# A change to a kernel

A Trainium2 kernel in raw Bass. Each change is traced through the code before it is run; then its result is given, and at the end why.

## The inputs

From the reference program:

~~~python
D_MODEL = 1024
BATCH = 1
SEQ = 256
DEPTH = 2
CHUNK = 64
Q_BLOCK = 128
EPS = 1e-6
MASK_VALUE = -1e30
TINY = 1e-30
H_A = 4
DK_A = D_MODEL // 16
DV_A = 2 * DK_A
ROT_DIM = DK_A // 4
ROPE_THETA = 500000.0
H_B = 4
DK_B = D_MODEL // 16
DV_B = D_MODEL // 16
C_WIDTH = D_MODEL // 4
CONV_WIDTH = 3
D_MIX = H_A * DV_A + H_B * DV_B + C_WIDTH
SPLIT_SIZES = (H_A * 2 * DK_A, H_A * 2 * DK_A, H_A * DV_A,
               H_B * DK_B, H_B * DK_B, H_B * DV_B, H_B * DV_B,
               C_WIDTH, C_WIDTH, C_WIDTH)
D_IN = H_A * (4 * DK_A + DV_A) + H_B * (2 * DK_B + 2 * DV_B) + 3 * C_WIDTH
N_GROUPS = 4
EXPERTS_PER_GROUP = 8
N_EXPERTS = N_GROUPS * EXPERTS_PER_GROUP
TOP_K_INNER = 2
D_EXPERT = D_MODEL // 2
MOE_BLOCK = 256
kernel_name = "hymba_style_hybrid_diffattn_hgrn2_shortconv_hmoe"
_drawn_inputs = setup_inputs
def setup_inputs(seed: int = 0) -> dict:
    key = jax.random.key(seed)
    ks = jax.random.split(key, 24)
    f32 = jnp.float32
    def nrm(k, shape, scale):
        return jax.random.normal(k, shape, f32) * scale
    def gain(k, shape):
        return 1.0 + 0.02 * jax.random.normal(k, shape, f32)
    x = jax.random.normal(ks[0], (BATCH, SEQ, D_MODEL), f32)
    offsets = jax.random.randint(ks[1], (BATCH, 1), 0, 64, dtype=jnp.int32) * CHUNK
    positions = (offsets + jnp.arange(SEQ, dtype=jnp.int32)[None, :]).astype(jnp.int32)
    return {
        "x": x,
        "positions": positions,
        "norm_mix_g": gain(ks[2], (DEPTH, D_MODEL)),
        "w_in": nrm(ks[3], (DEPTH, D_MODEL, D_IN), D_MODEL ** -0.5),
        "attn_q_norm_g": gain(ks[4], (DEPTH, DK_A)),
        "attn_k_norm_g": gain(ks[5], (DEPTH, DK_A)),
        "lambda_q1": nrm(ks[6], (DEPTH, DK_A), 0.1),
        "lambda_k1": nrm(ks[7], (DEPTH, DK_A), 0.1),
        "lambda_q2": nrm(ks[8], (DEPTH, DK_A), 0.1),
        "lambda_k2": nrm(ks[9], (DEPTH, DK_A), 0.1),
        "attn_subln_g": gain(ks[10], (DEPTH, DV_A)),
        "hgrn_lower_bounds": nrm(ks[11], (DEPTH, H_B * DK_B), 0.5),
        "hgrn_norm_g": gain(ks[12], (DEPTH, DV_B)),
        "conv_w": nrm(ks[13], (DEPTH, CONV_WIDTH, C_WIDTH), CONV_WIDTH ** -0.5),
        "w_out": nrm(ks[14], (DEPTH, D_MIX, D_MODEL), D_MIX ** -0.5),
        "norm_ffn_g": gain(ks[15], (DEPTH, D_MODEL)),
        "router_group_w": nrm(ks[16], (DEPTH, D_MODEL, N_GROUPS), D_MODEL ** -0.5),
        "router_group_b": nrm(ks[17], (DEPTH, N_GROUPS), 0.01),
        "router_expert_w": nrm(ks[18], (DEPTH, D_MODEL, N_EXPERTS), D_MODEL ** -0.5),
        "router_expert_b": nrm(ks[19], (DEPTH, N_EXPERTS), 0.01),
        "expert_w_gate": nrm(ks[20], (DEPTH, N_EXPERTS, D_MODEL, D_EXPERT), D_MODEL ** -0.5),
        "expert_w_up": nrm(ks[21], (DEPTH, N_EXPERTS, D_MODEL, D_EXPERT), D_MODEL ** -0.5),
        "expert_w_down": nrm(ks[22], (DEPTH, N_EXPERTS, D_EXPERT, D_MODEL), D_EXPERT ** -0.5),
    }
def setup_inputs(seed=0):
    import zlib
    import numpy as np
    out = dict(_drawn_inputs(seed))
    spreads = {}
    factors = {'attn_k_norm_g': 2.931,
     'hgrn_lower_bounds': 2.819,
     'hgrn_norm_g': 4.457,
     'router_group_b': 14.993,
     'router_expert_b': 10.726,
     'lambda_q2': 3.245,
     'attn_subln_g': 3.07,
     'norm_ffn_g': 3.719}
    for name, (base, spread) in spreads.items():
        noise = np.random.default_rng([zlib.crc32(name.encode()), seed]).standard_normal(out[name].shape)
        drawn = base * np.exp(spread * noise) if base else spread * noise
        out[name] = __import__('jax').numpy.asarray(drawn.astype(out[name].dtype))
    for name, factor in factors.items():
        out[name] = (out[name] * factor).astype(out[name].dtype)
    return out
~~~

## The kernel

This version passes the check below. Parts that the changes do not touch are left out, as marked.

~~~python
import math
from contextlib import ExitStack
import numpy as np
import concourse.bass as bass
from concourse import mybir
F32 = mybir.dt.float32
I32 = mybir.dt.int32
U32 = mybir.dt.uint32
ALU = mybir.AluOpType
ACT = mybir.ActivationFunctionType
AX = mybir.AxisListType.X
ds = bass.ds
P = 128
# ... lines 14 to 23 left out
    def __init__(self, sem, per, credit=0):
        self.sem, self.per, self.credit = sem, per, credit
    def after(self, turn, n):
        return turn * self.per + (n + self.credit)
class Chain:
    def __init__(self, signal, turn):
        self.own, self.turn, self.sem, self.n = signal, turn, signal.sem, 0
# ... lines 31 to 37 left out
def hybrid_trunk(nc, a, out):
    DEPTH, D = a["norm_mix_g"].shape
    SEQ = a["x"].shape[1]
    D_IN = a["w_in"].shape[2]
    TI = SEQ // P
    KT = D // P
# ... lines 44 to 59 left out
    CAP = 32
    UG = 4
    GROUPS = NE // UG
    MAXX = SEQ * NK // CAP
# ... lines 64 to 66 left out
    SLOT = 4096
# ... lines 68 to 71 left out
    with ctx:
        def sb(name, shape, dt=F32):
            return ctx.enter_context(nc.sbuf_tensor(name, shape, dt))
        def sig(name, per, credit=0):
            return Signal(ctx.enter_context(nc.semaphore(name)), per, credit)
# ... lines 77 to 79 left out
        hT = sb("hT", [P, KT, SEQ])
        mixT = hT
        ident = sb("ident", [P, P])
        before = sb("before", [P, P])
# ... lines 84 to 128 left out
        ye = u[:, 4:6, :].rearrange("p a n -> p (a n)")
        ye_last = u[:, 10, 0:2 * P]
# ... lines 131 to 133 left out
        gatT = u[:, 7, TI * P:2 * TI * P]
        gtmp_first = u[:, 8, 0:TI * P].rearrange("p (i c) -> p i c", i=TI)
        spread, spreadT = gtmp, u[:, 7, 0:TI * P]
# ... lines 137 to 190 left out
        psum = ctx.enter_context(nc.psum_tensor("psum", [P, 8, 512], F32))
        bank = [psum[:, i, :] for i in range(8)]
# ... lines 193 to 209 left out
        FIRST = [(3, IN_ROWS, 5), (2, AHEAD, IN_MAPS), (0, 1, IN_WORK), (4, XTRA, ASIDE)]
        SECOND = [(2, 3, 5), SET_C, SET_B, SET_A]
        SECOND_ODD = [(3, 2, 5)] + SECOND[1:]
        LATER = [SET_B, SET_A, SET_B, SET_A]
        LAST = [SET_C, SET_B, SET_A, SET_C]
# ... lines 215 to 220 left out
        def slot(s):
            if s == IN_MAPS:
                return maps[:, :, :].rearrange("p m n -> p (m n)")
            if s == IN_WORK:
                return work[:, 0:8, :].rearrange("p m n -> p (m n)")
            return ring[:, s, :]
        def down_tiles(s):
            if s == ASIDE:
                early = hT[:, :, :].rearrange("p (j k) t -> p j (k t)", j=2)
                return [early[:, j, :] for j in range(2)] + [x[:, j, :] for j in range(2)]
            tiles = slot(s).rearrange("p (j n) -> p j n", j=4)
# ... lines 232 to 238 left out
        pos_in, rows_in, out_done = sig("pos_in", 0), sig("rows_in", 0), sig("out_done", 0)
# ... lines 240 to 243 left out
        gain_in, params_in, router_in = sig("gain_in", 0), sig("params_in", 0), sig("router_in", 0)
        ring_full = [sig(f"ring_full{s}", 16 * loads(s, NE - 1))
# ... lines 246 to 256 stand in the diff
        sums_ok, h_ok, ht_ps, ht_sb = sig("sums_ok", 4), sig("h_ok", 2), sig("ht_ps", 8), sig("ht_sb", 8)
        rstd_ok, row_ps, row_sb = sig("rstd_ok", 1), sig("row_ps", 1), sig("row_sb", 1)
# ... lines 259 to 278 left out
        class Experts:
            def __init__(self, t, full):
                self.dve = sig(t + "dve", DVE_G, 1)
                self.gat_ok = sig(t + "gat_ok", 1)
                self.sel_ok, self.gath_ps, self.xg_ok = sig(t + "sel_ok", 1), sig(t + "gath_ps", 2), sig(t + "xg_ok", 2)
# ... lines 284 to 290 stand in the diff
        extra = Experts("x_", xring_full)
        block = ctx.enter_context(nc.Block())
        IN_TURN = [(part, i) for i in range(UG) for part in ("up", "down")]
# ... lines 294 to 301 stand in the diff
            e.wait_ge(routed.sem, routed.after(l, 1))
            settle(e)
            count = e.value_load(xinfo[0:1, l:l + 1, 0:1], min_val=0, max_val=MAXX // UG)
            prior = e.value_load(xinfo[0:1, l:l + 1, 1:2], min_val=0, max_val=DEPTH * MAXX // UG)
            return count, prior
# ... lines 307 to 310 left out
        def stream_ready(e, l, i):
            if l == 0:
                e.wait_ge(x_in[i].sem, 16)
            else:
                e.wait_ge(taken_dve.sem, taken_dve.after(l - 1, i + 1))
                e.wait_ge(taken_act.sem, taken_act.after(l - 1, i + 1))
        def rows(name):
# ... lines 318 to 322 left out
        def _(e):
# ... lines 324 to 329 left out
            def first_section(l):
# ... lines 331 to 334 left out
                for n in range(4):
                    part = slice(2 * n, 2 * n + 2)
# ... lines 337 to 349 left out
            for n, name in enumerate(("lambda_q1", "lambda_k1", "lambda_q2", "lambda_k2")):
                e.dma_start(lamv[:, n, :, :], rows(name)).then_inc(params_in.sem, 16)
            for n, name in enumerate(("attn_q_norm_g", "attn_k_norm_g")):
                e.dma_start(qkg[:, n, :, :], rows(name)).then_inc(params_in.sem, 16)
            e.dma_start(subg[:, :, :], rows("attn_subln_g")).then_inc(params_in.sem, 16)
            e.dma_start(hng[:, :, :], rows("hgrn_norm_g")).then_inc(params_in.sem, 16)
# ... lines 356 to 362 left out
            for l in range(DEPTH):
                w_out = a["w_out"][l:l + 1].rearrange("l (k p) n -> p (l k) n", k=KT)
                def part(full, s, ex, n):
                    if n < 2:
                        src = a[("expert_w_gate", "expert_w_up")[n]][l:l + 1, ds(ex, 1)].rearrange("l e (p k) n -> p (l e k n)", k=KT)
                        e.dma_start(slot(s), src).then_inc(full[s].sem, 16)
                    else:
                        src = a["expert_w_down"][l:l + 1, ds(ex, 1)].rearrange("l e (p j) n -> p (l e j) n", p=P)
                        e.dma_start(slot(s).rearrange("p (j n) -> p j n", j=4), src).then_inc(full[s].sem, 16)
                def half_down(dst, s, ex, half):
                    src = a["expert_w_down"][l:l + 1, ds(ex, 1)].rearrange("l e (p j) n -> p (l e j) n", p=P)
                    e.dma_start(dst, src[:, 2 * half:2 * half + 2, :]).then_inc(ring_full[s].sem, 16)
                def unit(full, S, turn, i, ex, at=LATER, back=2):
                    sg, su, sd = placed(l, at[i])
# ... lines 377 to 379 left out
                    e.wait_ge(S.ye_ps.sem, S.ye_ps.after(turn, i + 1 - back))
                    part(full, sd, ex, 2)
                first = l * GROUPS
                if l:
# ... lines 384 to 386 left out
                    e.wait_ge(main.ye_ps.sem, main.ye_ps.after(first, -2))
# ... lines 388 to 391 left out
                if l:
                    e.wait_ge(main.ye_ps.sem, main.ye_ps.after(first, -1))
# ... lines 394 to 404 left out
                for n, name in enumerate(("cb", "bi1")):
# ... lines 406 to 428 left out
                part(ring_full, place(l, FIRST[2][0]), 2, 0)
                part(ring_full, place(l, FIRST[2][1]), 2, 1)
# ... lines 431 to 437 stand in the diff
                e.wait_ge(gate_read.sem, gate_read.after(l, 1))
                part(ring_full, gate_slot, 4, four.index(gate_slot))
                e.wait_ge(gate_read.sem, gate_read.after(l, 2))
                part(ring_full, place(l, FIRST[1][0]), 4, 1 - four.index(gate_slot))
                e.wait_ge(main.ye_ps.sem, main.ye_ps.after(first, 1))
# ... lines 443 to 447 left out
                e.wait_ge(main.ye_ps.sem, main.ye_ps.after(first, 3))
# ... lines 449 to 455 left out
                e.wait_ge(main.ye_ps.sem, main.ye_ps.after(first + 1, 1))
# ... lines 457 to 460 left out
                count, prior = extra_groups(e, l)
                with e.If(count > 0):
                    with e.Fori(0, count) as t:
                        e.wait_ge(main.scat_ps.sem, main.scat_ps.after(l * GROUPS + GROUPS - 1, 0))
# ... lines 465 to 471 stand in the diff
                    unit(ring_full, main, last, i, (GROUPS - 1) * UG + i, LAST, 3)
                sg, su, sd = placed(l, LAST[UG - 1])
# ... lines 474 to 476 left out
                for half in range(2):
                    c = slice(half * SLOT // 2, half * SLOT // 2 + SLOT // 2)
# ... lines 479 to 493 stand in the diff
                e.wait_ge(cols_sb.sem, cols_sb.after(l, 1))
# ... lines 495 to 533 left out
            def level_masks(e, c):
# ... lines 535 to 538 left out
                for n, B in enumerate(LEVELS[1:], 1):
                    nc.gpsimd.memset(second_blocks(n, B), 1.0).then_inc(c.step(), 1)
                e.wait_ge(c.sem, c.last())
                for n, B in enumerate(LEVELS[1:], 1):
# ... lines 543 to 546 left out
                for n, B in enumerate(LEVELS[1:], 1):
# ... lines 548 to 551 left out
            nc.gpsimd.memset(ident[:, :], 0.0).then_inc(made.step(), 1)
# ... lines 553 to 560 left out
            nc.gpsimd.affine_select(out=ident[:, :], in_=ident[:, :], compare_op=ALU.not_equal, fill=1.0,
# ... lines 562 to 566 left out
            nc.gpsimd.iota(thr_cap, [[CAP, SEQ // CAP - 1]], base=CAP, channel_multiplier=0, allow_small_or_imprecise_dtypes=True).then_inc(made.step(), 1)
# ... lines 568 to 586 left out
        def _(e):
            T = nc.tensor
            for S in (main, extra):
                e.sem_inc(S.gu_ps.sem, 2)
                e.sem_inc(S.ye_ps.sem, 2)
            e.wait_ge(const_ok.sem, ONES_MADE)
            for n in range(WARM_UP):
                T.matmul(bank[7][:, 0:P], ones[:, :], ones[:, :], start=True, stop=True)
            e.wait_ge(const_ok.sem, IDENT_MADE)
# ... lines 596 to 605 stand in the diff
                if spread_too:
                    for i in range(TI):
                        T.transpose(bank[7][:, i * P:i * P + P], spread[:, i, :], ident[:, :])
                for i in range(TI):
                    last = T.transpose(bank[7][:, (TI + i) * P:(TI + i) * P + P], gat[:, i, :], ident[:, :])
                last.then_inc(S.gat_ps.sem, 1)
            def gathered(S, turn):
                e.wait_ge(S.sel_ok.sem, S.sel_ok.after(turn, 1))
                for half in range(2):
                    for k in range(4):
                        for i in range(TI):
                            last = T.matmul(bank[GU_BANK[half]][:, k * P:k * P + P], h[:, i, 4 * half + k, :], sel[:, i, :],
                                            start=(i == 0), stop=(i == TI - 1))
                    last.then_inc(S.gath_ps.sem, 1)
            def last_experts(l, turn, slots, loaded):
# ... lines 621 to 630 left out
                sg, su, sd = slots[i]
                W = [slot(n).rearrange("p (k n) -> p k n", k=KT) for n in (sg, su)]
                def half_up(part, ks):
                    for k in ks:
                        for j in range(4):
                            last = T.matmul(bank[LAST_GU[part]][CAP * j:CAP * j + CAP, 0:P],
# ... lines 637 to 649 stand in the diff
                    return last
                e.wait_ge(ring_full[sg].sem, loaded(sg, i))
# ... lines 652 to 682 stand in the diff
                    expert_units(S, turn, order[0:2], slots, loaded, True)
                    gate_transposes(S, turn)
                    expert_units(S, turn, order[2:], slots, loaded, True)
                else:
                    gate_transposes(S, turn)
                    expert_units(S, turn, order, slots, loaded)
# ... lines 689 to 698 stand in the diff
                    if part == "up":
                        e.wait_ge(S.full[sg].sem, loaded(sg, i))
                        e.wait_ge(S.full[su].sem, loaded(su, i))
                        if first_group and i < 2:
                            halves = [[slot(s)[:, k * 512:k * 512 + 512] for k in range(KT)] if s != IN_ROWS else up_rows for s in (sg, su)]
                            for part in range(2):
                                for k in range(KT):
                                    if i == 0 and part == 0 and k % 4 == 0:
                                        e.wait_ge(S.xg_ok.sem, S.xg_ok.after(turn, 1 + k // 4))
                                    for j in range(4):
                                        last = T.matmul(bank[GU_BANK[i]][CAP * j:CAP * j + CAP, P * part:P * part + P],
                                                        xg[:, k, CAP * i:CAP * i + CAP], halves[part][k][:, P * j:P * j + P],
# ... lines 711 to 714 left out
                        for k in range(KT):
                            if i == 0 and k % 4 == 0:
                                e.wait_ge(S.xg_ok.sem, S.xg_ok.after(turn, 1 + k // 4))
                            for j in range(4):
                                last = T.matmul(bank[GU_BANK[i % 2]][CAP * j:CAP * j + CAP, 0:2 * P], xg[:, k, CAP * i:CAP * i + CAP],
# ... lines 720 to 726 left out
                    e.wait_ge(S.full[sd].sem, loaded(sd, i))
                    if sd == ASIDE:
                        e.wait_ge(S.full[IN_HT].sem, loaded(IN_HT, i))
                    down = down_tiles(sd)
                    for j in range(4):
                        for q in range(4):
                            last = T.matmul(bank[5][CAP * q:CAP * q + CAP, 0:2 * P], actT[i % 2][:, CAP * j:CAP * j + CAP],
                                            down[j][:, 2 * P * q:2 * P * q + 2 * P], start=(j == 0), stop=(j == 3))
                    last.then_inc(S.ye_ps.sem, 1)
            for l in range(DEPTH):
                stream_ready(e, l, 0)
# ... lines 738 to 743 left out
                def project_rows(W, name):
                    i = int(name[2])
                    for k in range(KT):
                        last = T.matmul(bank[PROJ_BANK[name]][:, :], hT[:, k, i * P:i * P + P], W[:, k, :],
                                        start=(k == 0), stop=(k == KT - 1))
                    last.then_inc(proj_ps.sem, 1)
                def project_columns(W, name, pair):
                    for c in range(2):
                        for k in range(KT):
                            c0 = pair * 256 + c * P
                            last = T.matmul(bank[PROJ_BANK[name]][:, c * SEQ:c * SEQ + SEQ], W[:, k, c0:c0 + P], hT[:, k, :],
# ... lines 755 to 841 left out
                if l == 0:
                    e.wait_ge(rows_in.sem, 32)
                    T.transpose(bank[0][:, 0:DEPTH * 8], prow, ident[0:DEPTH * 8, 0:DEPTH * 8]).then_inc(pro_pe.sem, 1)
# ... lines 845 to 905 left out
                for i in range(TI):
                    for hd in range(HB):
                        pair, hh, o = hd // 2, hd % 2, (i * HB + hd) * DB
                        last = T.matmul(bank[OB_BANK][:, o:o + DB], sT[:, hh, pair * TI + i, :],
                                        bib[:, i, hd * DB:hd * DB + DB], start=True, stop=(i == 0))
                        if i:
                            last = T.matmul(bank[OB_BANK][:, o:o + DB], far[:, hh, pair, :],
# ... lines 913 to 921 left out
                for i in range(TI):
                    for c in range(2):
                        last = T.transpose(bank[OBT_BANK][:, (c * TI + i) * P:(c * TI + i) * P + P],
                                           ob[:, i * 256 + c * P:i * 256 + c * P + P], ident[:, :])
# ... lines 926 to 928 left out
                project_out(0, (4, 5), final=True)
                oa_transposes(1)
                project_out(1, (4, 5))
                def router_logits(i):
                    if i == 0:
                        e.wait_ge(router_in.sem, 16 * (1 + 4 * DEPTH))
                    for k in range(KT):
                        if k % 4 == 0:
                            e.wait_ge(ht_sb.sem, ht_sb.after(l, 5 + 2 * i + k // 4))
                        last = T.matmul(bank[4][:, i * 64:i * 64 + NE + NG], hT[:, k, i * P:i * P + P], wr[:, l, k, :],
                                        start=(k == 0), stop=(k == KT - 1))
                    if i == TI - 1:
# ... lines 941 to 956 stand in the diff
                T.matmul(bank[7][:, 0:NE], ones[:, :], picks[:, 0, :], start=True, stop=False)
                T.matmul(bank[7][:, 0:NE], ones[:, :], picks[:, 1, :], start=False, stop=True).then_inc(count_ps.sem, 1)
                e.wait_ge(h_ok.sem, h_ok.after(l, 1))
                keep_warm(2, 6)
                first, second, later, final = ([placed(l, slots) for slots in group] for group in (FIRST, SECOND_ODD if l % 2 else SECOND, LATER, LAST))
# ... lines 962 to 970 left out
                count, prior = extra_groups(e, l)
                with e.If(count > 0):
                    with e.Fori(0, count) as t:
                        e.wait_ge(main.scat_ps.sem, main.scat_ps.after(l * GROUPS + GROUPS - 1, 0))
                        experts(extra, prior + t, IN_TURN, later, lambda s, i: xring_full[s].after(prior + t, 16 * (i // 2 + 1)))
                last_experts(l, l * GROUPS + GROUPS - 1, final, unit_loaded(GROUPS - 1))
        @block.scalar
        def _(e):
            A = nc.scalar.activation
            def experts(S, turn, order):
# ... lines 981 to 983 left out
                A(gatT, bank[7][:, TI * P:2 * TI * P], ACT.Copy).then_inc(S.gat_sb.sem, 1)
                expert_units(S, turn, order[ahead:])
            def last_experts(l, turn):
                S, i = main, UG - 1
                e.wait_ge(S.gat_ps.sem, S.gat_ps.after(turn, 1))
                A(gat_both, bank[7][:, :], ACT.Copy).then_inc(S.gat_sb.sem, 1)
                expert_units(S, turn, LAST_TURN)
                e.wait_ge(gate_ps.sem, gate_ps.after(l, 1))
# ... lines 992 to 1000 stand in the diff
                        e.wait_ge(S.gu_ps.sem, S.gu_ps.after(turn, i + 1))
                        A(sil[i % 2], bank[GU_BANK[i % 2]][:, 0:P], ACT.Exp, scale=-1.0).then_inc(S.gu_exp.sem, 1)
                        continue
                    e.wait_ge(S.ye_ps.sem, S.ye_ps.after(turn, i + 1))
                    for q in range(2):
                        last = A(ye[CAP * i:CAP * i + CAP, 2 * P * q:2 * P * q + 2 * P], bank[5][CAP * q:CAP * q + CAP, 0:2 * P], ACT.Copy)
                    last.then_inc(S.ye_act.sem, 1)
            for l in range(DEPTH):
                def row_squares(n, i):
                    if n:
                        e.wait_ge(sums_ok.sem, sums_ok.after(l, n))
                    A(x_junk, x[:, i, :], ACT.Square, accum_out=ssq[:, i:i + 1]).then_inc(sums_ok.sem, 1)
                def copy_out(name):
                    e.wait_ge(proj_ps.sem, proj_ps.after(l, projected(name)))
                    dst, src = u[:, ROW_OF[name], :], bank[PROJ_BANK[name]][:, :]
                    if name in ("cb", "cc", "cx"):
                        A(dst, src, ACT.Copy).then_inc(proj_sb.sem, 1)
                    else:
                        i = int(name[2])
                        A(dst, src, ACT.Copy, scale=rstd[:, i:i + 1]).then_inc(proj_sb.sem, 1)
                def decays(n):
# ... lines 1022 to 1025 left out
                    if n == 8:
                        zv, dv, gv = (t.rearrange("p (h c t) -> p h c t", c=4, t=CHUNK) for t in (Z, hg[:, D_, :], hg[:, G_, :]))
                        A(zv[:, :, 0:2, :], dv[:, :, 0:2, :], ACT.Exp, scale=-1.0)
                        A(zv[:, :, 2, :], gv[:, :, 2, :], ACT.Exp)
                        A(zv[:, :, 3, :], dv[:, :, 3, :], ACT.Exp).then_inc(z_exp.sem, 1)
                        return
                    zv, dv, gv = (t.rearrange("p (b o t) -> p b o t", o=2, t=LEVELS[n]) for t in (Z, hg[:, D_, :], hg[:, G_, :]))
                    A(zv[:, :, 0, :], dv[:, :, 0, :], ACT.Exp, scale=-1.0)
                    A(zv[:, :, 1, :], (gv if LEVELS[n] == CHUNK else dv)[:, :, 1, :], ACT.Exp).then_inc(z_exp.sem, 1)
                def qk_squares(i):
# ... lines 1036 to 1038 left out
                    A(smf[:, 0:2 * 512].rearrange("p (j n) -> p j n", j=2), qk[:, :, i, :], ACT.Square).then_inc(qk_sq.sem, 1)
                def qkt_out(i):
                    for j in range(2):
                        e.wait_ge(qkt_ps.sem, qkt_ps.after(l, 2 * i + j + 1))
                        A(qkT[:, HA * j:HA * j + HA, i * P:i * P + P], bank[QKT_BANKS[i][j]][:, :].rearrange("p (h c) -> p h c", h=HA),
                          ACT.Copy).then_inc(qkt_sb.sem, 1)
                def softmax_exp(i):
# ... lines 1046 to 1049 left out
                    for m in range(HC):
                        at, o = (m // HA, m % HA * n) if i == 0 else (m // 2, m % 2 * n)
                        last = A(sm[:, m, 0:n], bank[SCORE_BANKS[i][at]][:, o:o + n], ACT.Exp, bias=negmax[:, i * HC + m:i * HC + m + 1],
                                 scale=DK ** -0.5, accum_out=denom[:, i * HC + m:i * HC + m + 1])
                    last.then_inc(exp_ok.sem, 1)
                def wt_out(n):
                    e.wait_ge(wt_ps.sem, wt_ps.after(l, n + 1))
                    A(wT[:, 4 * n:4 * n + 4, :], bank[WT_BANK[n]][:, :].rearrange("p (h c) -> p h c", h=4), ACT.Copy).then_inc(wt_sb.sem, 1)
# ... lines 1058 to 1069 left out
                A(rstd_row[:, :], bank[6][:, 0:SEQ], ACT.Copy).then_inc(row_sb.sem, 1)
                copy_out("aq0")
                copy_out("aq1")
                if l == 0:
                    e.wait_ge(pro_dve.sem, 1)
                    A(sinb[:, :, :], ang.rearrange("p (i n) -> p i n", i=TI), ACT.Sin)
                    A(cosb[:, :, :], angc.rearrange("p (i n) -> p i n", i=TI), ACT.Sin).then_inc(pro_act.sem, 1)
                    e.wait_ge(pro_dve.sem, 3)
                    A(lbt, lbt, ACT.Exp).then_inc(pro_act.sem, 1)
                e.wait_ge(cols_sb.sem, cols_sb.after(l, 1))
                A(hg[:, Z0_, :], bq, ACT.Exp, scale=-1.0).then_inc(hg_act.sem, 1)
                e.wait_ge(hg_dve.sem, hg_dve.after(l, 1))
                A(hg[:, Z0_ + 1, :], hg[:, D_, :], ACT.Exp, scale=-1.0).then_inc(hg_act.sem, 1)
# ... lines 1083 to 1087 left out
                A(hg[:, Z0_, :], hg[:, Z0_, :], ACT.Ln, scale=1.0 / LN_CUT).then_inc(hg_act.sem, 1)
                if l == 0:
                    e.wait_ge(lam_sum.sem, 1)
                    A(lam_e, lam_s, ACT.Exp).then_inc(lam_exp.sem, 1)
# ... lines 1092 to 1115 left out
                A(egate.rearrange("p (i n) -> p i n", i=TI), bib[:, :, HB * DB:2 * HB * DB], ACT.Exp, scale=-1.0).then_inc(gate_exp.sem, 1)
# ... lines 1117 to 1125 left out
                def oat_out(i):
                    e.wait_ge(oat_ps.sem, oat_ps.after(l, i + 1))
                    A(mixT[:, 0:4, i * P:i * P + P], bank[OAT_BANK[i]][:, :].rearrange("p (h c) -> p h c", h=4), ACT.Copy).then_inc(oat_sb.sem, 1)
# ... lines 1129 to 1135 left out
                A(mixT[:, 4:6, :], bank[OBT_BANK][:, :].rearrange("p (c t) -> p c t", c=2), ACT.Copy).then_inc(obt_sb.sem, 1)
                oat_out(1)
                for i in range(TI):
                    e.wait_ge(x_mixed.sem, x_mixed.after(l, 2 * i + 2))
                    row_squares(TI + i, i)
                    A(h[:, i, :, :], x[:, i, :].rearrange("p (c k) -> p k c", k=KT), ACT.Copy).then_inc(h_ok.sem, 1)
# ... lines 1142 to 1146 left out
                A(edif, edif, ACT.Exp).then_inc(exp_e.sem, 1)
# ... lines 1148 to 1150 left out
                count, prior = extra_groups(e, l)
                with e.If(count > 0):
                    with e.Fori(0, count) as t:
                        e.wait_ge(main.scat_ps.sem, main.scat_ps.after(l * GROUPS + GROUPS - 1, 0))
# ... lines 1155 to 1157 left out
        def _(e):
# ... lines 1159 to 1223 left out
            def last_experts(l, turn):
# ... lines 1225 to 1238 left out
                e.wait_ge(c.sem, c.last())
                V.transpose(actT[i % 2].rearrange("p (j c) -> p j c", j=4),
# ... lines 1241 to 1249 stand in the diff
                for i in range(TI):
                    TS(sel[:, i, :], iota[:, :], codes[:, i:i + 1], rstd[:, i:i + 1], ALU.is_equal, ALU.mult).then_inc(c.step(), 1)
# ... lines 1252 to 1263 left out
                if spread_too:
                    TT(gat, gat, other, ALU.add).then_inc(c.step(), 1)
                    e.wait_ge(c.sem, c.last())
                    for i in range(TI):
                        last = V.tensor_copy(spread[:, i, :].rearrange("p (q s) -> p q s", q=4),
                                             gat[:, i, CAP * (UG - 1):CAP * UG].unsqueeze(1).to_broadcast([P, 4, CAP]))
# ... lines 1270 to 1272 left out
                TS(codes, codes, -float(UG * CAP), None, ALU.add).then_inc(c.step(), 1)
                for half in range(2):
                    e.wait_ge(S.gath_ps.sem, S.gath_ps.after(turn, half + 1))
                    TT(xg[:, 4 * half:4 * half + 4, :], bank[GU_BANK[half]][:, :].rearrange("p (k c) -> p k c", k=4),
                       gffn[:, l, 4 * half:4 * half + 4].unsqueeze(2).to_broadcast([P, 4, P]), ALU.mult).then_inc(S.xg_ok.sem, 1)
                if meanwhile:
                    meanwhile()
            def expert_units(S, turn, order, c):
                for part, i in order:
# ... lines 1282 to 1295 left out
                    e.wait_ge(S.ye_ps.sem, S.ye_ps.after(turn, i + 1))
                    for q in range(2, 4):
                        last = V.tensor_copy(ye[CAP * i:CAP * i + CAP, 2 * P * q:2 * P * q + 2 * P], bank[5][CAP * q:CAP * q + CAP, 0:2 * P])
                    last.then_inc(S.ye_dve.sem, 1)
            for l in range(DEPTH):
                c = Chain(dve_m, l)
                def rsqrt(dst, sums, n, between=(), plus=None):
                    other = list(between)
                    m = sums.shape[1]
                    v, vh, w = rs_v[:, 0:m], rs_h[:, 0:m], rs_w[:, 0:m]
                    if plus:
                        STT(v, sums, 1.0 / n, plus[0], ALU.mult, ALU.add).then_inc(c.step(), 1)
                        STT(vh, sums, -0.5 / n, plus[1], ALU.mult, ALU.add).then_inc(c.step(), 1)
                    else:
                        TS(v, sums, 1.0 / n, EPS, ALU.mult, ALU.add).then_inc(c.step(), 1)
                        TS(vh, sums, -0.5 / n, -0.5 * EPS, ALU.mult, ALU.add).then_inc(c.step(), 1)
# ... lines 1312 to 1326 left out
                        STT(dst, w, 1.5, dst, ALU.add, ALU.mult).then_inc(c.step(), 1)
                    e.wait_ge(c.sem, c.last())
# ... lines 1329 to 1335 stand in the diff
                        e.wait_ge(const_ok.sem, IDENT_MADE)
                        e.wait_ge(gain_in.sem, 16)
# ... lines 1338 to 1341 left out
                    for i in range(TI):
                        last = TS(diag[:, i, :], ident[:, :], rstd[:, i:i + 1], None, ALU.mult)
# ... lines 1344 to 1350 left out
                def residual(i):
                    for half in range(2):
                        e.wait_ge(op_ps.sem, op_ps.after(l, 2 * i + half + 1))
                        xs = x[:, i, half * 512:half * 512 + 512]
                        TT(xs, bank[2 * i + half][:, :], xs, ALU.add).then_inc(x_mixed.sem, 1)
# ... lines 1356 to 1367 left out
                def hgrn_inputs():
# ... lines 1369 to 1387 left out
                    for p in range(HP):
                        s = slice(p * SEQ, p * SEQ + SEQ)
# ... lines 1390 to 1423 left out
                def scaled(n):
# ... lines 1425 to 1432 left out
                    for hh in range(2):
                        rows = slice(64 * hh, 64 * hh + 64)
# ... lines 1435 to 1635 left out
                STT(codes, eidf, float(CAP), rank4, ALU.mult, ALU.add).then_inc(c.step(), 1)
                TS(full4, rank4, float(CAP), NO_SLOT, ALU.is_ge, ALU.mult).then_inc(c.step(), 1)
# ... lines 1638 to 1652 left out
                def extra_units():
                    TS(full4, rank4, float(CAP), NO_SLOT, ALU.is_lt, ALU.mult).then_inc(c.step(), 1)
                    e.wait_ge(c.sem, c.last())
                    TT(over, counts.unsqueeze(2).to_broadcast([P, NE, SEQ // CAP - 1]),
                       thr_cap.unsqueeze(1).to_broadcast([P, NE, SEQ // CAP - 1]), ALU.is_gt).then_inc(c.step(), 1)
# ... lines 1658 to 1675 left out
                    TS(base4, base4, float(CAP), -float(CAP), ALU.mult, ALU.add).then_inc(c.step(), 1)
# ... lines 1677 to 1690 left out
                count, prior = extra_groups(e, l)
# ... lines 1692 to 1715 left out
~~~

## The check

Each version is built for the chip and then run in the instruction-level simulator with its race detector on. The run must end, and the outputs must be finite and agree with the reference within bounds. A version can fail by a data race, a semaphore race, a deadlock, NaN or inf, wrong values, a read of memory that it has not written, or a refusal by the build. The simulator fills memory that was never written with NaN and refuses most reads of bytes that still belong to an earlier tile.

## Change 1, to the kernel above

~~~diff
--- before.py
+++ after.py
@@ -246,11 +246,12 @@
                      for s in range(R + 7)]
         masks_again = sig("masks_again", MASKS)
         up_half = [sig(f"up_half{n}", 16) for n in range(2)]
-        down_half = [sig(f"down_half{n}", 16) for n in range(2)]
+        DOWN_PARTS = ((0, 1), (2,), (3,))
+        down_part = [sig(f"down_part{n}", 16) for n in range(len(DOWN_PARTS))]
         early_part = [sig(f"early_part{n}", 16) for n in range(3)]
         gate_read = sig("gate_read", 2)
-        seed_ps = sig("seed_ps", 4)
-        gate_ps, tail_half, tail_ps = sig("gate_ps", 1), sig("tail_half", 4), sig("tail_ps", TI)
+        seed_ps = sig("seed_ps", TI)
+        gate_ps, tail_ps = sig("gate_ps", 1), sig("tail_ps", 1)
         taken_dve, taken_act = sig("taken_dve", TI), sig("taken_act", TI)
         xring_full = [sig(f"xring_full{i}", 32) for i in range(R)]
         dve_m = sig("dve_m", DVE_M)
@@ -284,7 +285,7 @@
                 self.gat_ps, self.gat_sb = sig(t + "gat_ps", 1), sig(t + "gat_sb", 1)
                 self.gu_ps, self.gu_exp, self.act_ok = sig(t + "gu_ps", 4, 2), sig(t + "gu_exp", 4), sig(t + "act_ok", 4)
                 self.ye_ps, self.ye_act, self.ye_dve = sig(t + "ye_ps", 4, 2), sig(t + "ye_act", 4), sig(t + "ye_dve", 4)
-                self.scat_ps = sig(t + "scat_ps", 4)
+                self.scat_ps = sig(t + "scat_ps", TI)
                 self.full = full
         main = Experts("m_", ring_full)
         last_dve = sig("last_dve", DVE_LAST)
@@ -294,8 +295,11 @@
         OVERLAPPED = [("up", 0), ("up", 1), ("down", 0), ("up", 2), ("down", 1), ("up", 3), ("down", 2), ("down", 3)]
         LAST_TURN = [("up", 0), ("up", 1), ("down", 0), ("up", 2), ("down", 1), ("down", 2)]
         GU_BANK = (4, 6)
-        SUM_BANK = (0, 1, 2, 3)
+        QUARTERS = 4
+        HT_BANK = (5, 6, 2, 3, 0, 1, 2, 3)
         LAST_GU = (6, 7)
+        def sums(i, q):
+            return bank[q][:, i * 2 * P:i * 2 * P + 2 * P]
         def settle(e):
             e.sem_inc(settled.sem, 1)
         def extra_groups(e, l):
@@ -431,7 +435,7 @@
                 e.wait_ge(log_ps.sem, log_ps.after(l, 1))
                 half_down(hT[:, :, :].rearrange("p (j k) t -> p j (k t)", j=2), IN_HT, 3, 0)
                 e.wait_ge(h_ok.sem, h_ok.after(l, 2))
-                e.wait_ge(seed_ps.sem, seed_ps.after(l, 4))
+                e.wait_ge(seed_ps.sem, seed_ps.after(l, TI))
                 half_down(x[:, :, :], ASIDE, 3, 1)
                 four, five, six, seven = (placed(l, slots) for slots in (SECOND_ODD if l % 2 else SECOND))
                 gate_slot = place(l, FIRST[0][0])
@@ -465,7 +469,7 @@
                         for i in range(UG):
                             ex = e.value_load(xinfo[0:1, l:l + 1, ds(t * UG + (2 + i), 1)], min_val=0, max_val=NE - 1)
                             unit(xring_full, extra, prior + t, i, ex)
-                        e.wait_ge(extra.scat_ps.sem, extra.scat_ps.after(prior + t, 4))
+                        e.wait_ge(extra.scat_ps.sem, extra.scat_ps.after(prior + t, TI))
                         settle(e)
                 last = l * GROUPS + GROUPS - 1
                 for i in range(UG - 1):
@@ -479,15 +483,13 @@
                     e.dma_start(slot(su)[:, c], w_up[:, c]).then_inc(up_half[half].sem, 16)
                 e.wait_ge(main.ye_ps.sem, main.ye_ps.after(last, UG - 3))
                 w_down = a["expert_w_down"][l:l + 1, NE - 1:NE].rearrange("l e (p j) n -> p (l e j n)", p=P)
-                for half in range(2):
-                    c = slice(half * SLOT // 2, half * SLOT // 2 + SLOT // 2)
-                    e.dma_start(slot(sd)[:, c], w_down[:, c]).then_inc(down_half[half].sem, 16)
+                for n, js in enumerate(DOWN_PARTS):
+                    c = slice(js[0] * SLOT // 4, (js[-1] + 1) * SLOT // 4)
+                    e.dma_start(slot(sd)[:, c], w_down[:, c]).then_inc(down_part[n].sem, 16)
             for i in range(TI):
-                for half, taken in enumerate((taken_dve, taken_act)):
-                    c = slice(half * 512, half * 512 + 512)
-                    e.wait_ge(taken.sem, taken.after(DEPTH - 1, i + 1))
-                    e.dma_start(out[0][i * P:i * P + P, c], x[:, i, c]).then_inc(out_done.sem, 16)
-            e.wait_ge(out_done.sem, 16 * 2 * TI)
+                stream_ready(e, DEPTH, i)
+                e.dma_start(out[0][i * P:i * P + P], x[:, i, :]).then_inc(out_done.sem, 16)
+            e.wait_ge(out_done.sem, 16 * TI)
         @block.gpsimd
         def _(e):
             def cleared_buffers(e, l):
@@ -596,10 +598,10 @@
             def keep_warm(turns, b):
                 for n in range(turns):
                     T.matmul(bank[b][:, :], ident[:, :], h[:, 0, 0:4, :], start=True, stop=True)
-            def transposed_rows(i, rows):
+            def transposed_rows(n, rows):
                 for half in range(2):
                     for k in range(4):
-                        last = T.transpose(bank[2 * i + half][:, k * P:k * P + P], rows[:, 4 * half + k, :], ident[:, :])
+                        last = T.transpose(bank[HT_BANK[2 * n + half]][:, k * P:k * P + P], rows[:, 4 * half + k, :], ident[:, :])
                     last.then_inc(ht_ps.sem, 1)
             def gate_transposes(S, turn, spread_too=False):
                 e.wait_ge(S.gat_ok.sem, S.gat_ok.after(turn, 1))
@@ -637,13 +639,16 @@
                                             xg[:, k, CAP * i:CAP * i + CAP], W[part][:, k, P * j:P * j + P],
                                             start=(k == 0), stop=(k == KT - 1))
                     return last
-                def early_scatter(n):
+                def early_scatter(t, half):
                     early = CAP * (UG - 1)
-                    T.matmul(bank[SUM_BANK[n]][:, :], gatT[0:early, n // 2 * P:n // 2 * P + P], ye[0:early, n % 2 * 512:n % 2 * 512 + 512],
-                             start=False, stop=False).then_inc(S.scat_ps.sem, 1)
-                def half_down(half):
-                    e.wait_ge(down_half[half].sem, down_half[half].after(l, 16))
-                    for j in (2 * half, 2 * half + 1):
+                    for q in (2 * half, 2 * half + 1):
+                        last = T.matmul(sums(t, q), gatT[0:early, t * P:t * P + P], ye[0:early, q * 2 * P:q * 2 * P + 2 * P],
+                                        start=False, stop=False)
+                    if half:
+                        last.then_inc(S.scat_ps.sem, 1)
+                def part_down(n):
+                    e.wait_ge(down_part[n].sem, down_part[n].after(l, 16))
+                    for j in DOWN_PARTS[n]:
                         for q in range(4):
                             last = T.matmul(bank[5][CAP * q:CAP * q + CAP, 0:2 * P], actT[i % 2][:, CAP * j:CAP * j + CAP],
                                             down[j][:, 2 * P * q:2 * P * q + 2 * P], start=(j == 0), stop=(j == 3))
@@ -652,31 +657,26 @@
                 half_up(0, range(KT)).then_inc(gate_ps.sem, 1)
                 e.wait_ge(S.ye_act.sem, S.ye_act.after(turn, UG - 1))
                 e.wait_ge(S.ye_dve.sem, S.ye_dve.after(turn, UG - 1))
-                early_scatter(0)
+                early_scatter(0, 0)
                 e.wait_ge(up_half[0].sem, up_half[0].after(l, 16))
                 half_up(1, range(0, 4))
+                early_scatter(0, 1)
                 e.wait_ge(up_half[1].sem, up_half[1].after(l, 16))
                 half_up(1, range(4, KT)).then_inc(S.gu_ps.sem, 1)
-                early_scatter(1)
+                early_scatter(1, 0)
                 e.wait_ge(S.act_ok.sem, S.act_ok.after(turn, UG))
                 down = down_tiles(sd)
-                half_down(0)
-                early_scatter(2)
-                half_down(1).then_inc(S.ye_ps.sem, 1)
-                early_scatter(3)
+                part_down(0)
+                early_scatter(1, 1)
+                part_down(1)
+                part_down(2).then_inc(S.ye_ps.sem, 1)
                 e.wait_ge(S.ye_act.sem, S.ye_act.after(turn, UG))
                 e.wait_ge(S.ye_dve.sem, S.ye_dve.after(turn, UG))
-                def last_scatter(t, q, final):
-                    rows = slice(CAP * q, CAP * q + CAP)
-                    return T.matmul(bank[SUM_BANK[2 * t + q // 2]][:, q % 2 * 2 * P:q % 2 * 2 * P + 2 * P], spreadT[rows, t * P:t * P + P],
-                                    ye_last[rows, :], start=False, stop=final)
-                for t, q in ((0, 0), (0, 2), (1, 1), (1, 3)):
-                    last_scatter(t, q, False).then_inc(tail_half.sem, 1)
-                for n, (t, q) in enumerate(((0, 1), (0, 3), (1, 0), (1, 2))):
-                    e.wait_ge(tail_half.sem, tail_half.after(l, n + 1))
-                    last = last_scatter(t, q, True)
-                    if q in (2, 3):
-                        last.then_inc(tail_ps.sem, 1)
+                for t in range(TI):
+                    for q in range(QUARTERS):
+                        rows = slice(CAP * q, CAP * q + CAP)
+                        last = T.matmul(sums(t, q), spreadT[rows, t * P:t * P + P], ye_last[rows, :], start=False, stop=(t == TI - 1))
+                last.then_inc(tail_ps.sem, 1)
             def experts(S, turn, order, slots, loaded):
                 gathered(S, turn)
                 if order is OVERLAPPED:
@@ -689,10 +689,10 @@
                 e.wait_ge(S.gat_sb.sem, S.gat_sb.after(turn, 1))
                 e.wait_ge(S.ye_act.sem, S.ye_act.after(turn, 4))
                 e.wait_ge(S.ye_dve.sem, S.ye_dve.after(turn, 4))
-                for n in range(4):
-                    i, half = n // 2, n % 2
-                    T.matmul(bank[SUM_BANK[n]][:, :], gatT[:, i * P:i * P + P], ye[:, half * 512:half * 512 + 512],
-                             start=False, stop=False).then_inc(S.scat_ps.sem, 1)
+                for i in range(TI):
+                    for q in range(QUARTERS):
+                        last = T.matmul(sums(i, q), gatT[:, i * P:i * P + P], ye[:, q * 2 * P:q * 2 * P + 2 * P], start=False, stop=False)
+                    last.then_inc(S.scat_ps.sem, 1)
             def expert_units(S, turn, order, slots, loaded, first_group=False):
                 for part, i in order:
                     sg, su, sd = slots[i]
@@ -941,16 +941,19 @@
                         last.then_inc(log_ps.sem, 1)
                 def stream_rows(i):
                     e.wait_ge(x_mixed.sem, x_mixed.after(l, 2 * i + 2))
-                    transposed_rows(i, x[:, i, :].rearrange("p (c k) -> p k c", k=KT))
+                    transposed_rows(TI + i, x[:, i, :].rearrange("p (c k) -> p k c", k=KT))
                 stream_rows(0)
                 e.wait_ge(oat_sb.sem, oat_sb.after(l, 2))
                 project_out(1, (0, 1, 2, 3), final=True)
                 router_logits(0)
                 stream_rows(1)
                 router_logits(1)
-                for n in range(4):
-                    T.matmul(bank[SUM_BANK[n]][:, :], ident[:, :], x[:, n // 2, n % 2 * 512:n % 2 * 512 + 512],
-                             start=True, stop=False).then_inc(seed_ps.sem, 1)
+                def seed(i):
+                    for q in range(QUARTERS):
+                        last = T.matmul(sums(i, q), ident[:, :], x[:, i, q * 2 * P:q * 2 * P + 2 * P], start=(i == 0), stop=False)
+                    last.then_inc(seed_ps.sem, 1)
+                for i in range(TI):
+                    seed(i)
                 e.wait_ge(picks_ok.sem, picks_ok.after(l, 1))
                 T.matmul(bank[5][:, 0:TI * NE], before[:, :], picks[:, :, :], start=True, stop=False)
                 T.matmul(bank[5][:, NE:2 * NE], ones[:, :], picks[:, 0, :], start=False, stop=True).then_inc(rank_ps.sem, 1)
@@ -992,9 +995,10 @@
                 A(sil[i % 2], bank[LAST_GU[0]][:, 0:P], ACT.Exp, scale=-1.0).then_inc(S.gu_exp.sem, 1)
                 e.wait_ge(S.ye_ps.sem, S.ye_ps.after(turn, UG))
                 A(ye_last[0:P // 2, :], bank[5][0:P // 2, 0:2 * P], ACT.Copy).then_inc(S.ye_act.sem, 1)
+                e.wait_ge(tail_ps.sem, tail_ps.after(l, 1))
                 for t in range(TI):
-                    e.wait_ge(tail_ps.sem, tail_ps.after(l, t + 1))
-                    A(x[:, t, 512:1024], bank[SUM_BANK[2 * t + 1]][:, :], ACT.Copy).then_inc(taken_act.sem, 1)
+                    A(x[:, t, 512:1024].rearrange("p (q n) -> p q n", q=2), psum[:, 2:4, t * 2 * P:t * 2 * P + 2 * P],
+                      ACT.Copy).then_inc(taken_act.sem, 1)
             def expert_units(S, turn, order):
                 for part, i in order:
                     if part == "up":
@@ -1241,9 +1245,9 @@
                             actv[i % 2].rearrange("p (r j) -> p j r", j=4)).then_inc(S.act_ok.sem, 1)
                 e.wait_ge(S.ye_ps.sem, S.ye_ps.after(turn, UG))
                 V.tensor_copy(ye_last[P // 2:P, :], bank[5][P // 2:P, 0:2 * P]).then_inc(S.ye_dve.sem, 1)
+                e.wait_ge(tail_ps.sem, tail_ps.after(l, 1))
                 for t in range(TI):
-                    e.wait_ge(tail_ps.sem, tail_ps.after(l, t + 1))
-                    V.tensor_copy(x[:, t, 0:512], bank[SUM_BANK[2 * t]][:, :]).then_inc(taken_dve.sem, 1)
+                    V.tensor_copy(x[:, t, 0:512].rearrange("p (q n) -> p q n", q=2), psum[:, 0:2, t * 2 * P:t * 2 * P + 2 * P]).then_inc(taken_dve.sem, 1)
                 c.end()
             def gathered(S, turn, codes, l, c, meanwhile=None, prepare=None, spread_too=False):
                 other = gtmp_first if prepare else gtmp
@@ -1329,7 +1333,7 @@
                 def take_transposed(n, gain):
                     i, half = n % 4 // 2, n % 2
                     e.wait_ge(ht_ps.sem, ht_ps.after(l, n + 1))
-                    TT(hT[:, 4 * half:4 * half + 4, i * P:i * P + P], bank[n % 4][:, :].rearrange("p (k c) -> p k c", k=4),
+                    TT(hT[:, 4 * half:4 * half + 4, i * P:i * P + P], bank[HT_BANK[n]][:, :].rearrange("p (k c) -> p k c", k=4),
                        gain[:, l, 4 * half:4 * half + 4].unsqueeze(2).to_broadcast([P, 4, P]), ALU.mult).then_inc(ht_sb.sem, 1)
                 def mixer_norm():
                     if l == 0:
~~~

### Trace

1. The hunks, in order.
- Semaphores: `down_half` (2) becomes `down_part` (3); `seed_ps` per 4→TI; `tail_half` goes; `tail_ps` per TI→1.
- `scat_ps` per 4→TI.
- `SUM_BANK` becomes `sums(i, q)` = bank q, columns 256i to 256i+256; `HT_BANK` is added.
- Sync: waits `seed_ps` TI and `extra.scat_ps` TI; the last down load in three parts; one store per row tile.
- PE: `transposed_rows` banks; `early_scatter`, `part_down`, final scatter loop, group scatter, seeds.
- ACT and DVE: one `tail_ps` wait, then two-bank PSUM reads; `take_transposed` bank.

2. Semaphore budget. `down_part` adds one and `tail_half` removes one, so the count is unchanged. TI = 256 // 128 = 2.

3. `seed_ps`. `last.then_inc(seed_ps.sem, 1)` sits after the q loop in `seed(i)`: two increments a layer. Sync waits 2l+2. The last matmul's completion covers the earlier ones, since the Trainium skill's TensorE page states matmuls start and end in program order. `half_down(x[:, :, :], ...)` thus overwrites x only after all eight seeds read it.

4. `scat_ps`. A normal group increments once per i, twice in all. In the last group the calls are (0,0), (0,1), (1,0), (1,1), and `if half:` increments on two of them. So every turn gives 2, and layer 1's turn 4 starts at 8. The printed waits `main.scat_ps.after(l * GROUPS + GROUPS - 1, 0)` ask 6 for layer 0, which groups 0 to 2 give. `extra.scat_ps.after(prior + t, TI)` asks for both of its turn. Other waits on it, if any, are in left-out lines.

5. Seeds and written bits. `start=(i == 0)`: seed(0) with q = 0..3 clears and writes columns 0:256 of banks 0 to 3. Does seed(1), with start False, add to stale logits or transposes in columns 256:512? The PSUM page states that `first_mm` clears the bits of the whole 2 KiB bank on the written quadrants, and M is 128, so all four quadrants are cleared. seed(1) therefore overwrites 256:512. No other write to those banks stands between the two. A True start at i = 1 would instead have cleared tile 0's bits; the code avoids that. Later scatters use start False and add on set bits.

6. Are banks 0 to 3 free at seed(0), which now touches all four? `router_logits(1)` waits `ht_sb.after(l, 5 + 2 + 1)` = 8, so `take_transposed` 4 to 7 have read banks 0, 1, 2, 3. `residual` read its banks before `x_mixed` 4, awaited in `stream_rows(1)`. Closed.

7. `HT_BANK`. Router: `transposed_rows(TI + i, ...)` gives n = 2, 3, so entries 4..7 = banks 0,1,2,3; DVE reads `bank[HT_BANK[n]]`, n = 4..7. These are the old banks. The mixer call lies in left-out lines; with n = 0, 1 it writes 5,6,2,3, and `take_transposed` 0..3 reads 5,6,2,3, agreeing.

8. Bank 5 and 6 occupancy at layer 1. The PE has waited `ye_act` and `ye_dve` UG before the final scatter, so both bank-5 readers are done. Bank 6 held the gate product; its readers precede `act_ok`, awaited before `part_down(0)`. Free.

9. Layer 1's first transposes against the running evacuation. After `taken_* ` 3−2 = 1, tile 1 is still being read from columns 256:512 of all four banks. Would transposes of row 0 collide? They go to 5 and 6, not 0 and 1. Row 1 goes to 2 and 3, and `stream_ready(e, l, 1)` asks both taken counts to be 2, after which banks 0 to 3 are idle. The call for row 1 is in left-out lines.

10. Bank 6 is also read by `A(rstd_row[:, :], bank[6][:, 0:SEQ], ACT.Copy)`. Can that matmul overwrite transpose 1 before DVE takes it? The matmul needs `diag` from DVE. `mixer_norm` waits `gain_in`, which only the takes need, before the diag lines; the takes themselves are left out at 1338–1341. Nothing printed shows the reverse order. Row projections of tile 0 read all eight k of hT, so they too need the takes of banks 5 and 6.

11. Down load. Slices are 0:2048, 2048:3072, 3072:4096, for j = (0,1), (2,), (3,). `down_tiles` splits 4096 into four of 1024, so each part holds its tiles. Waits are 16l+16, one DMA per semaphore per layer. `return last` still follows, so `part_down(2).then_inc` fires after j = 3, q = 3. start is j 0 and stop j 3, unchanged.

12. `early_scatter(t, half)` covers q 0..3 for both t over four calls, K = 96, `ye[0:96, 256q:256q+256]`; ye rows 0:96 were awaited by `ye_act`/`ye_dve` UG−1. All eight regions are added once.

13. Final scatter, row tiles. q uses stationary rows 32q to 32q+32, a separate row tile, and the PSUM page warns that different row tiles may not write one bank together. Trips: (0,0)→bank 0 tile 0; (0,1)→bank 1 tile 1; (0,3)→bank 3 tile 3; (1,0)→bank 0 tile 0; (1,3)→bank 3 tile 3. Each bank sees one row tile, so removing `tail_half` takes no needed order away. The earlier K = 96 write `early_scatter(1, 1)` in banks 2 and 3 precedes the `ye_ps` increment, whose consumers are awaited through `ye_act`, so it has completed.

14. `tail_ps`: one increment a layer on (1,3), wait l+1; in-order matmul completion covers all eight. Columns 0:256 end with stop False, but the bank's later matmul carries stop True, and the PSUM page says `last_mm` has no observable effect.

15. Evacuation. ACT reads `psum[:, 2:4, 256t:256t+256]` to x columns 512:1024 viewed (2, 256): q 2 and 3 in order. DVE reads banks 0, 1 to columns 0:512. Disjoint banks, so no collision; the advanced page allows one instruction to read several PSUM banks, and both sides are fp32 with dim 0 the partition.

16. Output. `stream_ready(e, DEPTH, i)` takes the else branch: taken 2(DEPTH−1)+i+1 on both. Two stores of [128, 1024], 32 in total, matching `16 * TI`. The shared semaphore is awaited only at its full total.

17. Names: `sums` as a parameter of `rsqrt` shadows locally and harmlessly; PE's `half_down` has no printed caller left.

18. Weighing. No fault follows from the printed lines. The riskiest new access is seed(1) with start False on a shared bank, closed by `start=(i == 0)` and the bank-wide clear; next is the mixer's use of banks 5 and 6, whose neighbours are partly left out. The forecast is a pass.

Verdict before the run: it passes the check (chance of passing: 83 in 100).

### Result

The version passed the check. It also gave the right result on a Trainium2 chip.

## Why change 1 passed

A near version failed with a data race:

~~~text
PsumBankConflict: PSUM bank conflict (core 0): PE WRITE(psum) and the earlier DVE READ(psum) both use PSUM bank 0, partitions 0-31, and nothing orders them: the earlier instruction is DVE instruction #647 and engine PE is only synchronized with DVE instructions through #646.
Prior Instruction I-6289 : DVE TensorCopy out=[dt.float32@x_set+1024:[[2048, 128], [1, 512]]] in=[dt.float32@psum_set+256:[[4096, 128], [512, 2], [1, 256]]]  update:S[taken_dve]++1
[cut]
~~~

From that version to this one:

~~~diff
--- before.py
+++ after.py
@@ -297,4 +297,5 @@
         GU_BANK = (4, 6)
         QUARTERS = 4
+        HT_BANK = (5, 6, 2, 3, 0, 1, 2, 3)
         LAST_GU = (6, 7)
         def sums(i, q):
@@ -598,8 +599,8 @@
                 for n in range(turns):
                     T.matmul(bank[b][:, :], ident[:, :], h[:, 0, 0:4, :], start=True, stop=True)
-            def transposed_rows(i, rows):
+            def transposed_rows(n, rows):
                 for half in range(2):
                     for k in range(4):
-                        last = T.transpose(bank[2 * i + half][:, k * P:k * P + P], rows[:, 4 * half + k, :], ident[:, :])
+                        last = T.transpose(bank[HT_BANK[2 * n + half]][:, k * P:k * P + P], rows[:, 4 * half + k, :], ident[:, :])
                     last.then_inc(ht_ps.sem, 1)
             def gate_transposes(S, turn, spread_too=False):
@@ -941,5 +942,5 @@
                 def stream_rows(i):
                     e.wait_ge(x_mixed.sem, x_mixed.after(l, 2 * i + 2))
-                    transposed_rows(i, x[:, i, :].rearrange("p (c k) -> p k c", k=KT))
+                    transposed_rows(TI + i, x[:, i, :].rearrange("p (c k) -> p k c", k=KT))
                 stream_rows(0)
                 e.wait_ge(oat_sb.sem, oat_sb.after(l, 2))
@@ -1333,5 +1334,5 @@
                     i, half = n % 4 // 2, n % 2
                     e.wait_ge(ht_ps.sem, ht_ps.after(l, n + 1))
-                    TT(hT[:, 4 * half:4 * half + 4, i * P:i * P + P], bank[n % 4][:, :].rearrange("p (k c) -> p k c", k=4),
+                    TT(hT[:, 4 * half:4 * half + 4, i * P:i * P + P], bank[HT_BANK[n]][:, :].rearrange("p (k c) -> p k c", k=4),
                        gain[:, l, 4 * half:4 * half + 4].unsqueeze(2).to_broadcast([P, 4, P]), ALU.mult).then_inc(ht_sb.sem, 1)
                 def mixer_norm():
~~~

The riskiest point is the start of layer 1. `sums(i, q)` now puts both row tiles in every bank: tile 0 in columns 0:256 of banks 0 to 3, tile 1 in columns 256:512. The visible `stream_ready(e, l, 0)` waits for only one increment of each of `taken_dve` and `taken_act`. The copies of tile 1 may then still read all four banks.

The keeping line is `HT_BANK = (5, 6, 2, 3, 0, 1, 2, 3)`: the first row's transposes go to banks 5 and 6. The wait on both `ye_act` and `ye_dve` before the final scatter shows bank 5 drained, and `act_ok` does so for bank 6.

The near version wrote `bank[2 * i + half]`, so bank 0 came first. Its message names a DVE read at `psum_set+256`, writing `x_set+1024`: the tile 1 copy of banks 0 and 1. PE was synchronized only through DVE #646, likely the tile 0 copy.

In the passing kernel before the change, `SUM_BANK` gave tile 0 banks 0 and 1 and tile 1 banks 2 and 3, so one taken count freed what row 0 overwrote.

The rule, in the message and the Trainium skill's PSUM page, is conflict by bank and quadrant; disjoint columns do not help.

The trace in hindsight. The forecast was right. Step 9 decided it, naming the running evacuation of tile 1 and banks 5 and 6; step 18 nevertheless ranked the seeds as riskiest.

Step 4 is false. "layer 1's turn 4 starts at 8": `GROUPS = NE // UG` is 32 // 4 = 8, so layer 1 starts at turn 8, with `scat_ps` at 16. "asks 6 for layer 0, which groups 0 to 2 give": the wait is on turn 7 and asks 14, given by groups 0 to 6. The conclusion stands.

Steps 7, 9 and 10 rested partly on left-out lines: the mixer's `transposed_rows` calls and the order of takes before the diag matmul. The pass settles these doubts for the simulator, and the chip run gave the right result.

To carry over. When accumulators are re-laid so that two row tiles share a PSUM bank, recheck every wait that counts tiles evacuated: one tile copied no longer frees the bank for the next matmul or transpose.
